# A change to a kernel

A Trainium2 kernel in Tile for eight cores. Each change is traced through the code before it is run; then its result is given, and at the end why.

## The inputs

From the reference program:

~~~python
D_MODEL = 1024
BATCH = 1
SEQ = 256
DEPTH = 2
HEAD_DIM = 64
H_A = 4
H_B = 4
H_C = 8
D_MIX = (H_A + H_B + H_C) * HEAD_DIM
IDX_HEADS = 8
IDX_DIM = 64
TOPK_MAX = 256
DILATIONS = ((128, 1), (512, 4), (2048, 16))
Q_BLOCK = 128
D_FF = 2816
N_MOD = 9
IN_COLS = 3 * D_MIX + IDX_HEADS * IDX_DIM + IDX_DIM + IDX_HEADS
EPS = 1e-6
kernel_name = 'hybrid_dsa_stickbreak_dilated_macaron_adaln'
_drawn_inputs = setup_float32
def setup_float32(seed: int = 0) -> dict:
    key = jax.random.key(0)
    ks = jax.random.split(key, 24)
    f32 = jnp.float32
    L, D = DEPTH, D_MODEL
    def nrm(k, shape, scale):
        return jax.random.normal(k, shape, f32) * scale
    def gain(k, shape):
        return 1.0 + 0.05 * jax.random.normal(k, shape, f32)
    return {
        'x': nrm(ks[0], (BATCH, SEQ, D), 1.0),
        'c': nrm(ks[1], (BATCH, D), 1.0),
        'w_ada': nrm(ks[2], (L, D, N_MOD * D), 0.5 * D ** -0.5),
        'b_ada': nrm(ks[3], (L, N_MOD * D), 0.02),
        'norm_ffn1': gain(ks[4], (L, D)),
        'w_gate1': nrm(ks[5], (L, D, D_FF), D ** -0.5),
        'w_up1': nrm(ks[6], (L, D, D_FF), D ** -0.5),
        'w_down1': nrm(ks[7], (L, D_FF, D), D_FF ** -0.5),
        'norm_mix': gain(ks[8], (L, D)),
        'w_in': nrm(ks[9], (L, D, IN_COLS), D ** -0.5),
        'qn_a': gain(ks[10], (L, HEAD_DIM)),
        'kn_a': gain(ks[11], (L, HEAD_DIM)),
        'qn_c': gain(ks[12], (L, HEAD_DIM)),
        'kn_c': gain(ks[13], (L, HEAD_DIM)),
        'g_out': gain(ks[14], (L, D_MIX)),
        'w_out': nrm(ks[15], (L, D_MIX, D), D_MIX ** -0.5),
        'norm_ffn2': gain(ks[16], (L, D)),
        'w_gate2': nrm(ks[17], (L, D, D_FF), D ** -0.5),
        'w_up2': nrm(ks[18], (L, D, D_FF), D ** -0.5),
        'w_down2': nrm(ks[19], (L, D_FF, D), D_FF ** -0.5),
    }
def setup_float32(seed=0):
    import zlib
    import numpy as np
    out = dict(_drawn_inputs(seed))
    spreads = {}
    factors = {'norm_ffn1': 3.479,
     'qn_a': 6.543,
     'kn_a': 7.548,
     'qn_c': 5.5,
     'kn_c': 6.939,
     'norm_ffn2': 4.286}
    for name, (base, spread) in spreads.items():
        noise = np.random.default_rng([zlib.crc32(name.encode()), seed]).standard_normal(out[name].shape)
        drawn = base * np.exp(spread * noise) if base else spread * noise
        out[name] = jnp.asarray(drawn.astype(out[name].dtype))
    for name, factor in factors.items():
        out[name] = (out[name] * factor).astype(out[name].dtype)
    return out
def setup_inputs():
    return {k: jnp.asarray(v).astype(jnp.bfloat16) for k, v in setup_float32(0).items()}
~~~

## The kernel

This version passes the check below. Parts that the changes do not touch are left out, as marked.

~~~python
import contextlib
import numpy as np
import concourse.bass as bass
from concourse import mybir
BF = mybir.dt.bfloat16
H16 = mybir.dt.float16
F32 = mybir.dt.float32
I32 = mybir.dt.int32
ALU = mybir.AluOpType
ACT = mybir.ActivationFunctionType
AX = mybir.AxisListType
GROUPS = [list(range(8))]
# ... lines 13 to 24 left out
        "norm_ffn2": (None, CORES),
        "w_gate1": (None, None, CORES),
        "w_up1": (None, None, CORES),
        "w_down1": (None, CORES, None),
        "w_gate2": (None, None, CORES),
        "w_up2": (None, None, CORES),
        "w_down2": (None, CORES, None),
        "w_out": (None, None, CORES),
    }
def _consts():
    slopes = np.exp2(-8.0 * np.arange(1, 13, dtype=np.float32) / 12).astype(np.float32)
    i = np.arange(12)
    sa, sc = slopes[i % 3 == 2], slopes[i % 3 != 2]
    T = np.arange(256)
    dist = (T[:, None] - T[None, :])
    causal = dist >= 0
    c = {}
    c["identf"] = np.eye(128, dtype=np.float32)
    c["ident16"] = np.eye(128, dtype=np.float16)
    blk = np.zeros((128, 128), np.float16)
    blk[:64, :64] = 1 / 64
# ... lines 46 to 52 stand in the diff
        return np.stack([hi, (b - hi.astype(np.float32)).astype(np.float16)], axis=-2)
    ba = np.zeros((8, 128, 256), np.float32)
    bc = np.zeros((8, 128, 384), np.float32)
    cnt = (dist <= 128) * 1 + (dist % 4 == 0) * 1 + (dist % 16 == 0) * 1
    cnt = np.where(causal, cnt, 0)
    lc = np.where(cnt > 0, np.log(np.maximum(cnt, 1)), NEG).astype(np.float32)
# ... lines 59 to 76 stand in the diff
    with tc.manual_schedule(engines={ET.PE, ET.DVE, ET.Activation, ET.SP}):
        _body(tc, ins, outs[0])
def _body(tc, ins, out):
    nc = tc.nc
    cn = {k: nc.inline_tensor(v, name="c_" + k) for k, v in _consts().items()}
    with contextlib.ExitStack() as es:
        pool = es.enter_context(tc.sbuf_pool(name="sb", bufs=1))
        rot = es.enter_context(tc.sbuf_pool(name="rot", bufs=1))
        ps = es.enter_context(tc.psum_pool(name="ps", bufs=1))
        def mm_tile(shape, dt=F32, name="mm"):
            return ps.tile(shape, dt, name=name, tag="mm", bufs=6)
        def sm_tile(shape, dt=F32, name="sm"):
            return ps.tile(shape, dt, name=name, tag="sm", bufs=2)
        def tmp(shape, dt, name, bufs=1):
            return rot.tile(shape, dt, name=name, tag=name, bufs=bufs)
        def mm(*a, **k):
            return nc.tensor.matmul(*a, **k)
        SYNC = mybir.DependencyInfo(mybir.DependencyClass.Sync, mybir.DependencyReason.DATA)
        chain = []
        todo = []
        def start(dst, src, after=None):
            i = nc.sync.dma_start(out=dst, in_=src)
# ... lines 99 to 103 left out
        def dma(dst, src):
            todo.append((dst, src))
        def issue(n=None, after=None):
            n = len(todo) if n is None else n
            for dst, src in todo[:n]:
                start(dst, src, after)
            del todo[:n]
# ... lines 111 to 115 left out
        def load_const(name, shape, src, dt):
            t = pool.tile(shape, dt, name=name)
            dma(t[:], src)
            return t
# ... lines 120 to 137 left out
        nc.sync.dma_start(out=ident16[:], in_=cn["ident16"][:, :])
# ... lines 139 to 142 left out
        nc.gpsimd.dma_start(out=rows[0:18, :], in_=bada[:, bass.ds(pidp * 128, 128)])
        pc_ = sm_tile([128, 1], name="pcond")
# ... lines 145 to 165 left out
        def load_heads(l, cols):
            for dst, off, idx in cols:
                dma(win[l][1][:, :, dst:dst + 64], ins["w_in"][l][:, bass.ds(idx * 64 + off, 64)].rearrange("(j p) f -> p j f", p=128))
        def load_v(l):
            load_heads(l, ((256, 512, hd), (320, 1864, hd), (384, 3144, pid)))
        def load_in(l, part):
            w = ins["w_in"][l]
            ti, th = win[l]
            if part == 0:
                s = w[:, 768:1352].rearrange("(j p) f -> p j f", p=128)
                for a in range(4):
                    dma(ti[:, 2 * a:2 * a + 2, 0:512], s[:, 2 * a:2 * a + 2, 0:512])
                load_heads(l, ((448, 1352, hd),))
            else:
                dma(ti[:, :, 576:648], w[:, 1280:1352].rearrange("(j p) f -> p j f", p=128))
                dma(ti[:, :, 512:576], w[:, bass.ds(hd * 64 + 1608, 64)].rearrange("(j p) f -> p j f", p=128))
                load_heads(l, ((0, 0, hd), (64, 2120, pid), (128, 256, hd), (192, 2632, pid)))
        def load_out(l):
            t = pool.tile([128, 12, 128], BF, name=f"wo{l}")
# ... lines 185 to 188 left out
        gu, wd, win, wo = {}, {}, {}, {}
        gu[0, 1] = load_gu(0, 1)
        issue(3)
        pid = nc.partition_id()
        hf = pid % 2
        hd = pid // 2
# ... lines 195 to 199 left out
        blk = load_const("blk", [128, 128], cn["blk"][:, :], H16)
# ... lines 201 to 217 left out
        def warm(n):
            t = mm_tile([128, 512], name="warm")
            for i in range(n):
                mm(t[:], lhsT=ident16[:], rhs=wz[:], start=True, stop=True)
        def exchange(dst, src, stream, **kw):
            with tc.collective(replica_groups=GROUPS, shared_outs=[dst], sems=1, stream=stream) as cc:
                (recv,) = cc.sems
                inc = cc.remote_dma_broadcast_einops(dst, src, remote_sem=recv, **kw)
                cc.wait_inc(recv, inc, acquire=[dst])
        def gather(dst, src, stream):
            exchange(dst, src, stream, repeat="R p f -> S p R f")
        def a2a(dst, src, stream):
            exchange(dst, src, stream, rearrange="R p S f -> S p R f")
# ... lines 231 to 239 left out
        def mods_send(l, ms, name):
            nm = len(ms)
            p = sm_tile([128, nm, 8], name="pm" + name)
# ... lines 243 to 250 left out
        def mods_recv(l, mr, nm, name, spans):
            red = pool.tile([128, nm], F32, name="red" + name)
            first = nc.vector.tensor_reduce(out=red[:], in_=mr[:].rearrange("p r m -> p m r"), axis=AX.X, op=ALU.add)
# ... lines 254 to 258 left out
        def gain_cols(l, s0, s1):
            nc.vector.scalar_tensor_tensor(out=gain[l][:, s0:s1], in0=md[l][:, 3 * s0 + 1:3 * s1 - 1:3], scalar=1.0,
                                           in1=colt[:, 18 + 2 * s0 + l:17 + 2 * s1 + l:2], op0=ALU.add, op1=ALU.mult)
# ... lines 262 to 266 left out
        def col_pay():
            return tmp([128, PW], H16, "pay", 4)
        xT = [pool.tile([128, 128], F32, name=f"xT{h}") for h in range(2)]
        xp = sm_tile([128, 256], BF, name="xp")
        for h in range(2):
            nc.tensor.transpose(xp[:, h * 128:(h + 1) * 128], x0[:, h, :], identb[:])
        rt = sm_tile([128, 32], BF, name="rt")
# ... lines 274 to 276 left out
        for h in range(2):
            nc.vector.tensor_copy(xT[h][:], xp[:, h * 128:(h + 1) * 128])
            sq0.append(tmp([128, 128], BF, "sq", 2))
            nc.scalar.activation(sq0[h][:], xT[h][:], ACT.Square)
        nc.vector.tensor_copy(colt[:], rt[:])
        nc.vector.tensor_copy(identf[:], ident16[:])
        pay0 = [col_pay() for _ in range(2)]
        def x_pre(l, s):
            pay = col_pay()
            nc.gpsimd.tensor_copy(pay[:, 128:130], md[l][:, 3 * s:3 * s + 1].to_broadcast([128, 2]))
            return pay
        def x_first(l, s, h, pay, dve=False):
            sq = tmp([128, 128], BF, "sq", 2)
            nc.scalar.activation(sq[:], xT[h][:], ACT.Square)
            if dve:
                nc.vector.tensor_scalar(out=pay[:, 0:128], in0=xT[h][:], scalar1=gain[l][:, s:s + 1], scalar2=None, op0=ALU.mult)
            else:
                nc.scalar.mul(pay[:, 0:128], xT[h][:], gain[l][:, s:s + 1])
            return pay, sq
        def x_send(ctx, h, rcv):
            pay, sq = ctx
            st = sm_tile([128, 1], name="st")
            mm(st[:], lhsT=sq[:], rhs=cst[:], start=True, stop=True)
            x = nc.vector.tensor_scalar(out=pay[:, 130:132].bitcast(F32), in0=st[:], scalar1=EPS / 8, scalar2=None, op0=ALU.add)
            gather(rcv[:, h].bitcast(I32), pay[:].bitcast(I32), "AB"[h])
            return x
        sh = {}
        def shift_cols(l):
            p = pool.tile([128, 2], H16, name=f"shp{l}")
            nc.vector.tensor_copy(p[:], md[l][:, 3:4].to_broadcast([128, 2]))
# ... lines 307 to 310 left out
        def residual(p, l, s, h):
            nc.vector.scalar_tensor_tensor(out=xT[h][:], in0=p, scalar=gates[l][:, s:s + 1], in1=xT[h][:], op0=ALU.mult, op1=ALU.add)
        def ffn(l, i, s, rcv, nxt, prev, loads=(0, 0, 0, 0, 0), hook=None, between=None):
            wg, wu = gu[l, i]
            d = wd[l, i]
            hid = [tmp([128, 3, 128], H16, "hid", 2) for _ in range(2)]
            rb = [None, None]
            def r_first(h):
                ms = tmp([128, 1], F32, "msf", 2)
                nc.vector.tensor_reduce(out=ms[:], in_=rcv[:, h, :, 130:132].bitcast(F32).rearrange("p k c -> p c k"), axis=AX.X, op=ALU.add)
# ... lines 321 to 324 left out
            def gu_mm(h, b, q):
                o, n = MB[b]
                m = 128 if h else 129
                P[h, b, q] = mm_tile([128, m], name="pgu")
# ... lines 329 to 331 left out
            def rbcast(h, rc):
                rp = sm_tile([128, 128], name="rp")
                mm(rp[:], lhsT=rc[:].to_broadcast([128, 128]), rhs=identf[:], start=True, stop=True)
# ... lines 335 to 352 left out
            def hidden(h, b):
                n = MB[b][1]
                nc.vector.scalar_tensor_tensor(out=hid[h][0:n, b, :], in0=T[h, b][0:n, 1, :], scalar=BC[b][0:n, 1:2],
                                               in1=SG[h, b][0:n, :], op0=ALU.add, op1=ALU.mult)
            def down(h):
                snd = tmp([128, 8, 128], H16, "snd", 2)
                p = [mm_tile([128, 2, 128], name="pd") for _ in range(4)]
                for b, (o, n) in enumerate(MB):
                    for r in range(8):
                        mm(p[r // 2][:, r % 2, :], lhsT=d[0:n, b, r * 128:(r + 1) * 128], rhs=hid[h][0:n, b, :],
                           start=(b == 0 and r % 2 == 0), stop=(b == 2), skip_group_check=True)
# ... lines 364 to 371 left out
            def finish(h, rs):
                if nxt is None:
                    def last():
                        po = mm_tile([128, 128], name="po")
# ... lines 376 to 385 left out
                def a():
                    acc = mm_tile([128, 128], name="acc")
                    for k in range(8):
                        mm(acc[:], lhsT=ident16[:], rhs=rs[:, k, :], start=(k == 0), stop=(k == 7))
                    pay = x_pre(nl, ns)
                    residual(acc[:], l, s, h)
                    box.append(x_first(nl, ns, h, pay, ns == 1 and h == 1))
# ... lines 393 to 414 left out
            if nxt is None:
                dgate = tmp([128, 128], H16, "dgate")
                nc.vector.tensor_scalar(out=dgate[:], in0=ident16[:], scalar1=gates[l][:, s:s + 1], scalar2=None, op0=ALU.mult)
# ... lines 418 to 434 left out
            g_evac(1, 2)
            gu_mm(1, 2, 1)
            issue(loads[3], fA[1]())
            hidden(1, 1)
            u_evac(1, 2)
            if i == 1:
                nc.scalar.preload_act_table_set("natural_log_exp_and_others")
            hidden(1, 2)
            end = finish(1, down(1))
            return end
        def diag(dst, n, col):
            nc.vector.tensor_scalar(out=dst, in0=ident16[0:n, 0:n], scalar1=col, scalar2=None, op0=ALU.mult)
        def rsqrt(dst, src, n, bias=0.0):
            t = tmp([128, n], F32, "ln", 2)
            nc.scalar.activation(t[:], src, ACT.Ln, bias=bias)
            nc.scalar.activation(dst, t[:], ACT.Exp, scale=-0.5)
        def mix(l, rm, nxt, prev, loads, hook, hook2):
            ti, th = win[l]
            rm_st = rm[:, :, :, 130:132].bitcast(F32)
            ms, rc = [None, None], [None, None]
# ... lines 455 to 464 stand in the diff
            def spread(h):
                rp = sm_tile([128, 128], name="rp2")
                mm(rp[:], lhsT=ms[h][:].to_broadcast([128, 128]), rhs=identf[:], start=True, stop=True)
                ln = tmp([128, 128], F32, "lnm", 2)
                nc.scalar.activation(ln[:], rp[:], ACT.Ln)
                nc.scalar.activation(rib[:, hs[h]], ln[:], ACT.Exp, scale=0.5)
                nc.scalar.activation(rbq[:, hs[h]], ln[:], ACT.Exp, scale=-0.5)
                nc.scalar.mul(msr[:, hs[h]], rp[:], EPS)
            def col_rc(h):
                rc[h] = tmp([128, 1], F32, "rc", 2)
                rsqrt(rc[h][:], ms[h][:], 1)
            def proj_kk(h, n):
                p = mm_tile([128, n], name="pkk")
                for j in range(8):
                    x = mm(p[:], lhsT=ti[:, j, 512:640], rhs=rm[:, h, j, 0:n], start=(j == 0), stop=False, skip_group_check=True)
                    if h == 1 and j == 0:
                        issue(loads[1], x)
                return p
            def proj_qk(h, n):
                p = mm_tile([128, 2, n], name="pqk")
                for q in range(2):
                    for j in range(8):
                        mm(p[:, q, :], lhsT=th[:, j, q * 128:q * 128 + 128], rhs=rm[:, h, j, 0:n],
                           start=(q == 0 and j == 0), stop=False, skip_group_check=True)
                return p
            def proj_v(h):
                for j in range(8):
                    mm(pv[:, h, :], lhsT=rm[:, h, j, 0:128], rhs=th[:, j, 256:448], start=(h == 0 and j == 0), stop=False, skip_group_check=True)
                rank1(pv[:, h, :], rib[0:1, hs[h]], br[:, 0:192])
            def rank1(dst, lhsT, rhs):
                mm(dst, lhsT=lhsT, rhs=rhs, start=False, stop=True, skip_group_check=True)
            KK = tmp([128, 256], H16, "KK")
            ki2 = tmp([128, 256], H16, "ki2")
            QK = tmp([128, 2, 256], H16, "QK")
            Q1, K1 = QK[:, 0, :], QK[:, 1, :]
            V = tmp([128, 2, 192], H16, "V")
            def evac_kk(h, p):
                nc.vector.tensor_mul(KK[:, hs[h]], p[:, 0:128], rbq[:, hs[h]])
                nc.vector.tensor_mul(ki2[0:64, hs[h]], p[64:128, 0:128], rbq[64:128, hs[h]])
            def evac_v(h):
                nc.scalar.mul(V[:, h, :], pv[:, h, :], rc[h][:])
            def norm_sq(p):
                sqk = tmp([128, 2, 128], BF, "sqk", 2)
                nc.scalar.activation(sqk[:], p[:, :, 0:128], ACT.Square)
                return sqk
            def norm_rs(h, sqk):
                pn = sm_tile([128, 2, 128], name="pn")
                mm(pn[:], lhsT=blk[:], rhs=sqk[:], start=True, stop=False, skip_group_check=True)
                for q in range(2):
                    mm(pn[:, q, :], lhsT=cmean[:], rhs=msr[:, hs[h]], start=False, stop=True, skip_group_check=True)
                nb = tmp([128, 2, 128], F32, "nb", 2)
                nc.scalar.activation(nb[:], pn[:], ACT.Ln)
                nc.scalar.activation(nb[:], nb[:], ACT.Exp, scale=-0.5)
                return nb
# ... lines 519 to 524 stand in the diff
                pb = mm_tile([128, 5], name="pb")
                for i in range(i0, i1):
                    w, o, n = QI[i]
                    for j in range(8):
                        mm(pb[0:n, i:i + 1], lhsT=w[:, j, o:o + n], rhs=sh[l][:, j, 0:1], start=(i == i0 and j == 0), stop=(j == 7), skip_group_check=True)
                m = min(i1, 4)
                nc.scalar.copy(bci[:, i0:m], pb[:, i0:m])
                if i1 == 5:
                    nc.scalar.copy(bci[0:64, 4:5], pb[0:64, 4:5])
            if l:
                shift_qi(0, 2)
            kA = proj_kk(0, 129)
            stats(0)
            bc = tmp([128, 3], F32, "bck")
            nc.scalar.copy(bc[:, 0:1], kA[:, 128:129])
            spread(0)
            qA = proj_qk(0, 129)
            nc.scalar.copy(bc[:, 1:3], qA[:, :, 128])
            bd = tmp([128, 3, 128], H16, "bdk")
            diag(bd[:, 0, :], 128, bc[:, 0:1])
            prev[0]()
# ... lines 546 to 560 stand in the diff
            br = tmp([1, 200], H16, "brow")
            def row(w, o, n, d):
                pbr = mm_tile([1, n], name="pbr")
                for j in range(8):
                    mm(pbr[:], lhsT=sh[l][:, j, 0:1], rhs=w[:, j, o:o + n], start=(j == 0), stop=(j == 7))
                nc.scalar.copy(br[:, d:d + n], pbr[:])
            row(ti, 640, 8, 192)
            col_rc(0)
            stats(1)
            norm_mul(0, qA, nbA)
            kB = proj_kk(1, 128)
# ... lines 572 to 595 stand in the diff
                    eng.tensor_scalar(out=wdg[:, h, :], in0=ident16[:], scalar1=wsel[:, h:h + 1], scalar2=None, op0=ALU.mult)
            wdiag((5, 7), nc.gpsimd)
            wdiag((0, 2), nc.vector)
# ... lines 599 to 606 stand in the diff
            wdiag((1, 3, 4, 6), nc.vector)
            rl = tmp([128, 8, 256], H16, "rl")
            for gp in range(2):
                pr = [mm_tile([128, 2, 256], name="pr") for _ in range(2)]
                for g in range(2):
                    for q in range(2):
                        ksrc = (ki2 if q == 0 else KK)[64 * q:64 * q + 64, :]
                        mm(pr[q][:, g, :], lhsT=qi[64 * q:64 * q + 64, 2 * gp + g, :], rhs=ksrc, start=True, stop=True)
                nc.vector.tensor_scalar(out=rl[:, 4 * gp:4 * gp + 3:2, :], in0=pr[0][:], scalar1=0.0, scalar2=None, op0=ALU.max)
                nc.scalar.activation(rl[:, 4 * gp + 1:4 * gp + 4:2, :], pr[1][:], ACT.Relu)
            psc = sm_tile([128, 256], name="psc")
            for i, h in enumerate((0, 2, 1, 3, 5, 7, 4, 6)):
                mm(psc[:], lhsT=wdg[:, h, :], rhs=rl[:, h, :], start=(i == 0), stop=(i == 7))
            S = tmp([128, 256], F32, "S")
            nc.vector.tensor_add(S[:], psc[:], idxmask[:])
            qB = proj_qk(1, 128)
            for q in range(2):
                rank1(qB[:, q, :], bd[:, 1 + q, :], rib[:, hs[1]])
# ... lines 625 to 637 stand in the diff
                    m8 = tmp([128, 8], F32, "m8", 2)
                    nc.vector.max(out=m8[:], in_=wk[:])
                    yield m8
                    if it < 7:
                        nwk = tmp([128, 256], F32, "wk", 2)
                        nc.vector.match_replace(out=nwk[:], in_to_replace=m8[:], in_values=wk[:], imm_value=-3.0e38)
                        wk = nwk
                        yield None
            tk = topk()
            def step(n):
                r = None
                for _ in range(n):
                    r = next(tk)
                return r
# ... lines 652 to 657 stand in the diff
            pa = mm_tile([128, 256], name="pa")
            for i in range(2):
                mm(pa[:], lhsT=ident16[:], rhs=biasa[:, i, :], start=(i == 0), stop=False, skip_group_check=True)
            pz = mm_tile([128, 256], name="pz")
            mm(pz[:], lhsT=ident16[:], rhs=maskb[:], start=True, stop=False)
            mm(pz[:], lhsT=qb[0:64, :], rhs=KK[0:64, ::-1], start=False, stop=True)
            zc = tmp([128, 256], F32, "tz")
            nc.scalar.activation(zc[:], pz[:], ACT.Relu, scale=-1.0, bias=zlim[:, 0:1])
            nc.scalar.activation(zc[:], zc[:], ACT.Exp, scale=-0.125, bias=zlim[:, 1:2])
            nc.scalar.activation(zc[:], zc[:], ACT.Ln, bias=1.0)
            uu = tmp([128, 256], F32, "uu")
# ... lines 669 to 675 stand in the diff
            col_rc(1)
            step(2)
            mx = tmp([128, 3], F32, "mx")
            lsum = tmp([128, 3], F32, "lsum")
            rls = tmp([128, 4], F32, "rls")
            pc = tmp([128, 384], H16, "pc")
            dg = tmp([128, 2, 128], H16, "dg")
            QB = ((0, 128), (128, 256))
            for q, (o, n) in enumerate(QB):
                nc.vector.tensor_reduce(out=mx[:, q:q + 1], in_=pl[:, o:o + n], axis=AX.X, op=ALU.max, negate=True)
            for q, (o, n) in enumerate(QB):
                nc.scalar.activation(pc[:, o:o + n], pl[:, o:o + n], ACT.Exp, bias=mx[:, q:q + 1], accum_out=lsum[:, q:q + 1])
            pp = tmp([128, 257], F32, "pp")
            nc.gpsimd.memset(pp[:, 0:1], 1.0)
            nc.vector.tensor_tensor_scan(out=pp[:, 1:257], data0=uu[:], data1=uu[:], initial=1.0, op0=ALU.mult, op1=ALU.bypass)
            ab = tmp([128, 256], H16, "ab")
            nc.gpsimd.tensor_tensor(out=ab[:, ::-1], in0=pp[:, 0:256], in1=pp[:, 1:257], op=ALU.subtract)
            evac_v(0)
            evac_v(1)
            rln = tmp([128, 2], F32, "rln")
            nc.scalar.activation(rln[:], lsum[:, 0:2], ACT.Ln)
            nc.scalar.activation(rls[:, 0:2], rln[:], ACT.Exp, scale=-1.0)
            step(4)
# ... lines 699 to 708 stand in the diff
            warm(2)
            ptb = tmp([128, 2, 128], H16, "ptb")
            nc.scalar.copy(ptb[:], pbt[:])
            pob = mm_tile([128, 192], name="pob")
            for b in range(2):
                mm(pob[64:128, 0:128], lhsT=V[:, b, 64:128], rhs=ptb[:, b, :], start=(b == 0), stop=(b == 1))
            pobq = sm_tile([128, 64], name="pobq")
# ... lines 716 to 722 stand in the diff
                mm(pct[:, 1 + b, :], lhsT=pc[:, 128 + b * 128:256 + b * 128], rhs=dg[:, 1, :], start=True, stop=True)
            warm(2)
            ptc = tmp([128, 3, 128], H16, "ptc")
            nc.scalar.copy(ptc[:], pct[:])
            poc = mm_tile([64, 256], name="poc")
            mm(poc[:, 0:128], lhsT=V[:, 0, 128:192], rhs=ptc[:, 0, :], start=True, stop=True)
            for b in range(2):
                mm(poc[:, 128:256], lhsT=V[:, b, 128:192], rhs=ptc[:, 1 + b, :], start=(b == 0), stop=(b == 1))
            pocq = sm_tile([128, 2, 64], name="pocq")
            mm(pocq[:, 0, :], lhsT=ptc[:, 0, :], rhs=V[:, 0, 128:192], start=True, stop=True)
            for b in range(2):
                mm(pocq[:, 1, :], lhsT=ptc[:, 1 + b, :], rhs=V[:, b, 128:192], start=(b == 0), stop=(b == 1))
            warm(4)
# ... lines 736 to 748 stand in the diff
            nc.vector.reciprocal(rls[:, 2:3], lsum[:, 2:3])
            pat = [mm_tile([128, 128], H16, name="pat") for _ in range(2)]
            for b in range(2):
                nc.tensor.transpose(pat[b][:], pac[:, b * 128:(b + 1) * 128], ident16[:])
            rlb = sm_tile([128, 64], name="rlb")
            for t in range(2):
                mm(rlb[64 * t:64 * t + 64, :], lhsT=rls[:, 2:3].to_broadcast([128, 64]), rhs=identf[:, 64 * t:64 * t + 64], start=True, stop=True)
            pta = [tmp([128, 128], H16, "pta", 2) for _ in range(2)]
            nc.vector.tensor_copy(pta[0][:], pat[0][:])
            nc.scalar.copy(pta[1][:], pat[1][:])
            nc.vector.tensor_scalar(out=rls[:, 3:4], in0=rls[:, 2:3], scalar1=1.0 / 16, scalar2=None, op0=ALU.mult)
            rlbs = tmp([128, 64], F32, "rlbs")
            nc.scalar.copy(rlbs[:], rlb[:])
            poaq = sm_tile([128, 64], name="poaq")
            for b in range(2):
                mm(poaq[:], lhsT=pta[b][:], rhs=V[:, b, 0:64], start=(b == 0), stop=(b == 1))
            poa = mm_tile([128, 64], name="poa")
# ... lines 766 to 783 stand in the diff
            ro = tmp([128, 6], F32, "ro")
            y3 = [tmp([128, 3, 128], H16, "y3", 2) for _ in range(2)]
# ... lines 786 to 803 stand in the diff
                for g in gs:
                    mm(pyt[h][:], lhsT=y3[h][:, g, :], rhs=ident16[:], start=(g == 0), stop=(g == 2))
            def scale_c(h):
                nc.scalar.mul(y3[h][:, 0, :], pyc[h][:], ro[:, h:h + 1])
            def scale_b(h):
                nc.vector.tensor_scalar(out=y3[h][:, 1, :], in0=pyb[h][:], scalar1=ro[:, 2 + h:3 + h], scalar2=None, op0=ALU.mult)
            heads_cb(0)
# ... lines 811 to 817 stand in the diff
            heads_a(0)
            heads_a(1)
            pays = [x_pre(nxt[0], nxt[1]) for _ in range(2)]
            nc.vector.tensor_scalar(out=y3[0][:, 2, :], in0=pya[0][:], scalar1=ro[:, 4:5], scalar2=None, op0=ALU.mult)
            nc.scalar.mul(y3[1][:, 2, :], pya[1][:], ro[:, 5:6])
            for h in range(2):
                pyt[h] = sm_tile([128, 128], name="pyt")
                join(h, (0, 1, 2))
            for h in range(2):
                residual(pyt[h][:], l, 1, h)
            if hook2:
                hook2(2, 3)
            else:
                warm(2)
            ctx = [x_first(nxt[0], nxt[1], h, pays[h]) for h in range(2)]
            x_send(ctx[0], 0, nxt[2])
            if hook2:
                hook2(3, 4)
            x_send(ctx[1], 1, nxt[2])
            if hook2:
                hook2(4, 5)
            table(ACT.Silu)
            warm(4)
# ... lines 841 to 843 left out
        for h in range(2):
            nc.vector.tensor_scalar(out=pay0[h][:, 0:128], in0=xT[h][:], scalar1=gain[0][:, 0:1], scalar2=None, op0=ALU.mult)
            x = nc.vector.tensor_copy(pay0[h][:, 128:130], md[0][:, 0:1].to_broadcast([128, 2]))
            x = x_send((pay0[h], sq0[h]), h, rcv)
        issue(6, x)
        warm(6)
        fin = pool.tile([128, 2, 8, 128], BF, name="fin")
        nop = (lambda: None, lambda: None)
        gcol = pool.tile([128, 4], F32, name="gcol")
        gam = pool.tile([128, 2], F32, name="gam")
        for dst, off, idx in ((0, 512, pid), (64, 256, hd)):
            nc.scalar.dma_start(out=rows[32:34, dst:dst + 64], in_=ins["g_out"][:, bass.ds(idx * 64 + off, 64)])
        for dst in (0, 64):
            nc.scalar.dma_start(out=rows[34:36, dst:dst + 64], in_=ins["g_out"][:, bass.ds(hd * 64, 64)])
# ... lines 858 to 860 left out
        def hook0():
            mrb = mods_send(0, [2, 3, 4], "b")
            rt2 = sm_tile([128, 32], BF, name="rt2")
            nc.tensor.transpose(rt2[:], rows[32:64, :], identb[32:64, 32:64])
            def post():
                nc.vector.tensor_copy(gcol[:], rt2[:, 0:4])
                colt2 = tmp([128, 4], F32, "colt2")
                nc.vector.tensor_copy(colt2[:], rt2[:, 4:8])
                nc.vector.scalar_tensor_tensor(out=gam[:], in0=colt2[:, 0:2], scalar=0.125, in1=colt2[:, 2:4], op0=ALU.mult, op1=ALU.mult)
# ... lines 870 to 874 left out
        def hook0b():
# ... lines 876 to 885 left out
        def hook1a(i0, i1):
            if i0 < 3:
                pmc[:] = [(sm_tile if i0 == 0 else mm_tile)([128, 5, 8], name="pmc")]
# ... lines 889 to 894 left out
        def between(m):
            p, ms_ = [], pool.tile([128, 8, 2], F32, name=f"me{m}")
            def piece(b):
                if b == 0:
                    p.append(sm_tile([128, 2, 8], name="pme"))
                mods_mms(1, range(m, m + 2), p[0], b, b + 1)
                if b == 1:
                    nc.scalar.copy(ms_[:], p[0][:].rearrange("p m b -> p b m"))
                    mrc.append(mods_a2a(ms_, 2, f"e{m}"))
            return piece
        def hook1():
            mods_recv(1, mrc[0], 5, "c", ((0, 5),))
            shift_cols(1)
            gain_cols(1, 0, 2)
            gate_cols(1, 0, 1)
        def hook2b():
            mods_recv(1, mrc[1], 2, "e", ((5, 7),))
            gate_cols(1, 1, 2)
        def hook2c():
            warm(2)
            def post():
                mods_recv(1, mrc[2], 2, "f", ((7, 9),))
                gain_cols(1, 2, 3)
                gate_cols(1, 2, 3)
            return post
        end = nop
        for l in range(2):
            rm = new_rcv(l, 1)
# ... lines 923 to 929 stand in the diff
                biasc = load_const("biasc", [128, 2, 384], cn["biasc"][bass.ds(pid, 1)].rearrange("o p s f -> (o p) s f"), H16)
                biasa = load_const("biasa", [128, 2, 256], cn["biasa"][bass.ds(pid, 1)].rearrange("o p s f -> (o p) s f"), H16)
                ada[1] = pool.tile([128, 9216], BF, name="ada1")
                for m in range(0, 9, 2):
# ... lines 934 to 940 stand in the diff
                win[1] = alloc_in(1)
                load_in(1, 1)
                load_in(1, 0)
                load_v(1)
                wo[1] = load_out(1)
            else:
                gu[1, 2] = load_gu(1, 2)
# ... lines 948 to 954 stand in the diff
            else:
                end = ffn(1, 2, 2, rcv2, None, nop)
                end[0]()
~~~

## The check

Each version is built for the chip and then run in the instruction-level simulator with its race detector on. The run must end, and the outputs must be finite and agree with the reference within bounds. A version can fail by a data race, a semaphore race, a deadlock, NaN or inf, wrong values, a read of memory that it has not written, or a refusal by the build. The simulator fills memory that was never written with NaN and refuses most reads of bytes that still belong to an earlier tile. Tile gives a tile its slot at its first write; tiles of one tag take their slots in the order in which the code first writes them, while other ready work may be reordered; a deadlock over slots is found when the kernel is built.

## Change 1, to the kernel above

~~~diff
--- before.py
+++ after.py
@@ -46,7 +46,8 @@
     blk[64:, 64:] = 1 / 64
     c["blk"] = blk
     im = np.where(causal, -T[None, :] * 1e-25, NEG).astype(np.float32)
-    c["idxmask"] = im.reshape(2, 128, 256)
+    own = [np.concatenate([np.arange(64) + h * 64, np.arange(64) + 128 + h * 64]) for h in range(2)]
+    c["idxmask"] = np.stack([im[own[h]] for h in range(2)])
     def split(b):
         b = np.maximum(b, -60000.0)
         hi = b.astype(np.float16)
@@ -59,18 +60,14 @@
     for r in range(8):
         h = r % 2
         full = np.where(causal, -sa[r // 2] * dist, NEG).astype(np.float32)
-        ba[r] = full[h * 128:(h + 1) * 128]
+        ba[r] = full[own[h]]
         full = np.where(cnt > 0, -sc[r] * dist, 0).astype(np.float32) + lc
         bc[r, :, 0:128] = full[0:128, 0:128]
         bc[r, :, 128:384] = full[128:256]
     c["biasa"] = split(ba)
     c["biasc"] = split(bc)
     mb = np.where(dist > 0, 0, -30000.0).astype(np.float16)[:, ::-1]
-    c["maskb"] = np.ascontiguousarray(mb).reshape(2, 128, 256)
-    hm = np.zeros((8, 128, 2), np.float32)
-    for r in range(8):
-        hm[r, :, r % 2] = 1.0
-    c["hmask"] = hm
+    c["maskb"] = np.stack([mb[own[h]] for h in range(2)])
     return c
 def kernel(tc, ins, outs):
     ET = mybir.EngineType
@@ -455,10 +452,16 @@
             rib = tmp([128, 256], H16, "rib")
             rbq = tmp([128, 256], F32, "rbq")
             msr = tmp([128, 256], BF, "msr")
-            qsl = bass.ds(hf * 128, 128)
+            osl = bass.ds(hf * 64, 64)
             hs = (slice(0, 128), slice(128, 256))
             def own(j):
-                return rm[:, bass.ds(hf, 1), j, 0:128].rearrange("p o t -> p (o t)")
+                return rm[:, :, j, osl]
+            def mine(t):
+                return t.rearrange("p (a t) -> p a t", a=2)[:, :, osl]
+            def part(t, f):
+                return t[:, bass.ds(hf * 64 + f * 128, 64)]
+            def two(t):
+                return t.rearrange("p (a t) -> p a t", a=2)
             def stats(h):
                 ms[h] = tmp([128, 1], F32, "ms", 2)
                 nc.vector.tensor_reduce(out=ms[h][:], in_=rm_st[:, h].rearrange("p k c -> p c k"), axis=AX.X, op=ALU.add)
@@ -519,6 +522,11 @@
             def norm_mul(h, p, nb):
                 nc.vector.scalar_tensor_tensor(out=QK[:, 0, hs[h]], in0=p[:, 0, 0:128], scalar=gam[:, l:l + 1], in1=nb[:, 0, :], op0=ALU.mult, op1=ALU.mult)
                 nc.vector.tensor_mul(QK[:, 1, hs[h]], p[:, 1, 0:128], nb[:, 1, :])
+            pqi = [mm_tile([128, 2, 128], name="pqi") for _ in range(2)]
+            def proj_qi(b, h):
+                for j in range(8):
+                    mm(pqi[b // 2][:, b % 2, h * 64:h * 64 + 64], lhsT=ti[:, j, b * 128:b * 128 + 128], rhs=rm[:, h, j, osl],
+                       start=(b % 2 == 0 and h == 0 and j == 0), stop=False, skip_group_check=True)
             QI = [(ti, b * 128, 128) for b in range(4)] + [(th, 448, 64)]
             bci = tmp([128, 5], F32, "bci")
             def shift_qi(i0, i1):
@@ -546,15 +554,16 @@
             rank1(kA[:, 0:128], bd[:, 0, :], rib[:, hs[0]])
             for q in range(2):
                 diag(bd[:, 1 + q, :], 128, bc[:, 1 + q:2 + q])
-            warm(2)
+            proj_qi(0, 0)
+            proj_qi(1, 0)
             issue(loads[0], prev[1]())
             for q in range(2):
                 rank1(qA[:, q, 0:128], bd[:, 1 + q, :], rib[:, hs[0]])
             sqA = norm_sq(qA)
-            if l:
-                warm(2)
-            else:
+            if not l:
                 shift_qi(0, 2)
+            proj_qi(2, 0)
+            proj_qi(3, 0)
             nbA = norm_rs(0, sqA)
             shift_qi(2, 5)
             evac_kk(0, kA)
@@ -572,24 +581,22 @@
             bi = tmp([128, 5, 128], H16, "bdi")
             for i, (w, o, n) in enumerate(QI):
                 diag(bi[0:n, i, 0:n], n, bci[0:n, i:i + 1])
-            pqi = [mm_tile([128, 2, 128], name="pqi") for _ in range(2)]
-            def proj_qi(b):
+            def bias_qi(b):
+                rank1(two(pqi[b // 2][:, b % 2, :]), bi[:, b, :], mine(rib[:]))
+            spread(1)
+            proj_qi(0, 1)
+            proj_qi(1, 1)
+            pwi = sm_tile([64, 2, 8], name="pwi")
+            for f in range(2):
                 for j in range(8):
-                    mm(pqi[b // 2][:, b % 2, :], lhsT=ti[:, j, b * 128:b * 128 + 128], rhs=own(j), start=(b % 2 == 0 and j == 0), stop=False, skip_group_check=True)
-            def bias_qi(b):
-                rank1(pqi[b // 2][:, b % 2, :], bi[:, b, :], rib[:, qsl])
-            spread(1)
-            proj_qi(0)
-            proj_qi(1)
-            pwi = sm_tile([128, 8], name="pwi")
-            for j in range(8):
-                mm(pwi[:], lhsT=own(j), rhs=ti[:, j, 640:648], start=(j == 0), stop=False)
-            mm(pwi[:], lhsT=rib[0:1, qsl], rhs=br[:, 192:200], start=False, stop=True)
+                    mm(pwi[:, f, :], lhsT=rm[:, f, j, osl], rhs=ti[:, j, 640:648], start=(f == 0 and j == 0), stop=False, skip_group_check=True)
+                rank1(pwi[:, f, :], part(rib[0:1, :], f), br[:, 192:200])
             rank1(kB[:], bd[:, 0, :], rib[:, hs[1]])
             bias_qi(0)
             bias_qi(1)
             wsel = tmp([128, 8], F32, "wsel")
-            nc.vector.tensor_copy(wsel[:], pwi[:])
+            for f in range(2):
+                nc.vector.tensor_copy(wsel[64 * f:64 * f + 64, :], pwi[:, f, :])
             wdg = tmp([128, 8, 128], H16, "wdg")
             def wdiag(hh, eng):
                 for h in hh:
@@ -599,8 +606,8 @@
             evac_kk(1, kB)
             qi = tmp([128, 4, 128], H16, "qi")
             nc.scalar.copy(qi[:, 0:2], pqi[0][:])
-            proj_qi(2)
-            proj_qi(3)
+            proj_qi(2, 1)
+            proj_qi(3, 1)
             bias_qi(2)
             bias_qi(3)
             nc.scalar.copy(qi[:, 2:4], pqi[1][:])
@@ -625,13 +632,13 @@
             sqB = norm_sq(qB)
             pqb = sm_tile([128, 128], name="pqb")
             for j in range(8):
-                mm(pqb[0:64, :], lhsT=th[:, j, 448:512], rhs=own(j), start=(j == 0), stop=False)
-            mm(pqb[0:64, :], lhsT=bi[0:64, 4, 0:64], rhs=rib[0:64, qsl], start=False, stop=True)
+                mm(two(pqb[0:64, :]), lhsT=th[:, j, 448:512], rhs=own(j), start=(j == 0), stop=False)
+            mm(two(pqb[0:64, :]), lhsT=bi[0:64, 4, 0:64], rhs=mine(rib[0:64, :]), start=False, stop=True)
             row(th, 256, 192, 0)
             qbr = tmp([128, 128], F32, "qbr")
             nc.scalar.copy(qbr[0:64, :], pqb[0:64, :])
             qb = tmp([128, 128], H16, "qb")
-            nc.gpsimd.tensor_tensor(out=qb[0:64, :], in0=qbr[0:64, :], in1=rbq[0:64, qsl], op=ALU.mult)
+            nc.gpsimd.tensor_tensor(out=two(qb[0:64, :]), in0=two(qbr[0:64, :]), in1=mine(rbq[0:64, :]), op=ALU.mult)
             def topk():
                 wk = S
                 for it in range(8):
@@ -652,6 +659,8 @@
             nbB = norm_rs(1, sqB)
             step(5)
             norm_mul(1, qB, nbB)
+            q1o = tmp([64, 128], H16, "q1o")
+            nc.gpsimd.tensor_copy(two(q1o[:]), mine(Q1[0:64, :]))
             pl = mm_tile([128, 384], name="pl")
             for i in range(2):
                 mm(pl[:], lhsT=ident16[:], rhs=biasc[:, i, :], start=(i == 0), stop=False, skip_group_check=True)
@@ -669,7 +678,7 @@
             nc.scalar.activation(uu[:], zc[:], ACT.Exp, scale=-1.0)
             mm(pl[:, 0:128], lhsT=Q1[64:128, 0:128], rhs=K1[64:128, 0:128], start=False, stop=True, skip_group_check=True)
             mm(pl[:, 128:384], lhsT=Q1[64:128, 128:256], rhs=K1[64:128, :], start=False, stop=True, skip_group_check=True)
-            mm(pa[:], lhsT=Q1[0:64, qsl], rhs=K1[0:64, :], start=False, stop=True, skip_group_check=True)
+            mm(pa[:], lhsT=q1o[:], rhs=K1[0:64, :], start=False, stop=True, skip_group_check=True)
             pv = mm_tile([128, 2, 192], name="pv")
             proj_v(0)
             proj_v(1)
@@ -699,10 +708,9 @@
             for q in range(2):
                 diag(dg[:, q, :], 128, rls[:, q:q + 1])
             post = hook() if hook else warm(2)
-            pay = tmp([128, 264], H16, "payo")
+            pay = tmp([128, 262], H16, "payo")
             nc.gpsimd.memset(pay[64:128, 128:256], 0.0)
             sqo = tmp([128, 64], F32, "sqo", 2)
-            sto = tmp([128, 4], F32, "sto")
             pbt = mm_tile([128, 2, 128], H16, name="pbt")
             for b in range(2):
                 nc.tensor.transpose(pbt[:, b, :], ab[:, b * 128:(b + 1) * 128], ident16[:])
@@ -716,7 +724,7 @@
             for b in range(2):
                 mm(pobq[:], lhsT=ptb[:, b, :], rhs=V[:, b, 64:128], start=(b == 0), stop=(b == 1))
             nc.scalar.mul(pay[64:128, 0:128], pob[64:128, 0:128], gcol[64:128, l:l + 1])
-            nc.scalar.activation(sqo[:], pobq[:], ACT.Square, scale=1.0 / 16, accum_out=sto[:, 2:3])
+            nc.scalar.activation(sqo[:], pobq[:], ACT.Square, scale=1.0 / 16, accum_out=pay[:, 260:262].bitcast(F32))
             pct = mm_tile([128, 3, 128], name="pct")
             mm(pct[:, 0, :], lhsT=pc[:, 0:128], rhs=dg[:, 0, :], start=True, stop=True)
             for b in range(2):
@@ -736,13 +744,12 @@
             nc.scalar.mul(pay[0:64, 0:256], poc[:], gcol[0:64, l:l + 1])
             for h in range(2):
                 nc.scalar.activation(sqo[:], pocq[:, h, :], ACT.Square, scale=512.0 ** -0.5, accum_out=pay[:, 256 + 2 * h:258 + 2 * h].bitcast(F32))
-            nc.gpsimd.tensor_tensor(out=pay[:, 260:264].bitcast(F32), in0=sto[:, 2:3].to_broadcast([128, 2]), in1=hmask[:], op=ALU.mult)
             m8 = step(4)
             mb = tmp([128, 256], F32, "mb")
             nc.vector.tensor_scalar(out=mb[:], in0=S[:], scalar1=m8[:, 7:8], scalar2=NEG, op0=ALU.is_lt, op1=ALU.mult)
             la2 = tmp([128, 256], F32, "la2")
             nc.vector.tensor_tensor_reduce(out=la2[:], in0=pa[:], in1=mb[:], scale=-1.0, scalar=3.0e38, op0=ALU.add, op1=ALU.min, accum_out=mx[:, 2:3])
-            oc = pool.tile([128, 8, 264], H16, name=f"oc{l}", tag="oc")
+            oc = pool.tile([128, 8, 262], H16, name=f"oc{l}", tag="oc")
             gather(oc[:].bitcast(I32), pay[:].bitcast(I32), "A")
             pac = tmp([128, 256], H16, "pac")
             nc.scalar.activation(pac[:], la2[:], ACT.Exp, bias=mx[:, 2:3], scale=-1.0, accum_out=lsum[:, 2:3])
@@ -766,18 +773,16 @@
             for t in range(2):
                 for b in range(2):
                     mm(poa[64 * t:64 * t + 64, :], lhsT=V[:, b, 0:64], rhs=pta[b][:, 64 * t:64 * t + 64], start=(b == 0), stop=(b == 1))
-            pay2 = tmp([128, 68], H16, "pay2")
-            nc.scalar.activation(sqo[:], poaq[:], ACT.Square, scale=rls[:, 3:4], accum_out=sto[:, 3:4])
-            nc.vector.scalar_tensor_tensor(out=pay2[:, 0:64], in0=poa[:], scalar=gcol[:, 2 + l:3 + l], in1=rlbs[:], op0=ALU.mult, op1=ALU.mult)
-            x = nc.vector.tensor_tensor(out=pay2[:, 64:68].bitcast(F32), in0=sto[:, 3:4].to_broadcast([128, 2]), in1=hmask[:], op=ALU.mult)
-            od = pool.tile([128, 8, 68], H16, name=f"od{l}", tag="od")
+            pay2 = tmp([128, 66], H16, "pay2")
+            nc.scalar.activation(sqo[:], poaq[:], ACT.Square, scale=rls[:, 3:4], accum_out=pay2[:, 64:66].bitcast(F32))
+            x = nc.vector.scalar_tensor_tensor(out=pay2[:, 0:64], in0=poa[:], scalar=gcol[:, 2 + l:3 + l], in1=rlbs[:], op0=ALU.mult, op1=ALU.mult)
+            od = pool.tile([128, 8, 66], H16, name=f"od{l}", tag="od")
             gather(od[:].bitcast(I32), pay2[:].bitcast(I32), "B")
             issue(loads[2], x)
             if hook2:
                 hook2(0, 2)
-                warm(3)
             else:
-                warm(4)
+                warm(1)
             if post:
                 post()
             so = tmp([128, 6], F32, "so")
@@ -786,18 +791,24 @@
             pyc = [mm_tile([128, 128], name="pyc") for _ in range(2)]
             pyb = [mm_tile([128, 128], name="pyb") for _ in range(2)]
             pya = [mm_tile([128, 128], name="pya") for _ in range(2)]
-            nc.vector.tensor_reduce(out=so[:, 0:4], in_=oc[:, :, 256:264].bitcast(F32).rearrange("p k c -> p c k"), axis=AX.X, op=ALU.add)
+            def own_sum(c, src):
+                for h in range(2):
+                    for f in range(2):
+                        nc.vector.tensor_reduce(out=so[64 * f:64 * f + 64, c + h:c + h + 1],
+                                                in_=src[64 * h:64 * h + 64, f:8:2, :].bitcast(F32).rearrange("p k c -> p c k"), axis=AX.X, op=ALU.add)
+            nc.vector.tensor_reduce(out=so[:, 0:2], in_=oc[:, :, 256:260].bitcast(F32).rearrange("p k c -> p c k"), axis=AX.X, op=ALU.add)
+            own_sum(2, oc[:, :, 260:262])
             rsqrt(ro[:, 0:4], so[:, 0:4], 4, epsc[:, 0:1])
             def heads_cb(h):
                 for k in range(8):
                     mm(pyc[h][:], lhsT=oc[0:64, k, hs[h]], rhs=wo[l][0:64, k, :], start=(k == 0), stop=(k == 7))
-                    if k % 2 == 0:
-                        mm(pyb[h][:], lhsT=oc[64:128, k + h, 0:128], rhs=wo[l][64:128, 4 + k // 2, :], start=(k == 0), stop=(k == 6))
+                    f = k % 2
+                    mm(pyb[h][64 * f:64 * f + 64, :], lhsT=oc[64:128, k, 64 * h:64 * h + 64], rhs=wo[l][64:128, 4 + k // 2, :], start=(k < 2), stop=(k > 5))
             def heads_a(h):
                 for kk in range(4):
-                    for t in range(2):
-                        w = wo[l][0:64, 8 + kk, :] if t == 0 else wo[l][64:128, kk, :]
-                        x = mm(pya[h][64 * t:64 * t + 64, :], lhsT=od[64 * t:64 * t + 64, 2 * kk + h, 0:64], rhs=w, start=(kk == 0), stop=(kk == 3))
+                    w = wo[l][64:128, kk, :] if h else wo[l][0:64, 8 + kk, :]
+                    for f in range(2):
+                        x = mm(pya[h][64 * f:64 * f + 64, :], lhsT=od[64 * h:64 * h + 64, 2 * kk + f, 0:64], rhs=w, start=(kk == 0), stop=(kk == 3))
                 return x
             pyt = [None, None]
             def join(h, gs):
@@ -811,7 +822,7 @@
             heads_cb(1)
             scale_b(0)
             scale_c(0)
-            nc.vector.tensor_reduce(out=so[:, 4:6], in_=od[:, :, 64:68].bitcast(F32).rearrange("p k c -> p c k"), axis=AX.X, op=ALU.add)
+            own_sum(4, od[:, :, 64:66])
             rsqrt(ro[:, 4:6], so[:, 4:6], 2, epsc[:, 0:1])
             scale_b(1)
             scale_c(1)
@@ -923,7 +934,6 @@
             end = ffn(l, 1, 0, rcv, (l, 1, rm), end, (0, 0, 7, 0, 3) if l == 0 else (3, 2, 4, 1, 0), hook0 if l == 0 else hook2b, between(7) if l else None)
             if l == 0:
                 load_ada(0, 5, 7)
-                hmask = load_const("hmask", [128, 2], cn["hmask"][bass.ds(pid, 1)].rearrange("o p f -> (o p) f"), F32)
                 idxmask = load_const("idxmask", [128, 256], cn["idxmask"][bass.ds(hf, 1)].rearrange("o p f -> (o p) f"), F32)
                 load_ada(0, 7, 9)
                 maskb = load_const("maskb", [128, 256], cn["maskb"][bass.ds(hf, 1)].rearrange("o p f -> (o p) f"), H16)
@@ -934,7 +944,7 @@
                     load_ada(1, m, min(m + 2, 9))
                 wo[0] = load_out(0)
                 gu[0, 2] = load_gu(0, 2)
-                n1 = len(todo) - 12
+                n1 = len(todo) - 11
                 wd[0, 2] = load_down(0, 2)
                 gu[1, 1] = load_gu(1, 1)
                 wd[1, 1] = load_down(1, 1)
@@ -948,7 +958,7 @@
                 wd[1, 2] = load_down(1, 2)
                 n1 = None
             rcv2 = new_rcv(l, 2)
-            mix(l, rm, (l, 2, rcv2), end, (10, n1, 4) if l == 0 else (0, None, 0), hook0b if l == 0 else hook2c, hook1a if l == 0 else None)
+            mix(l, rm, (l, 2, rcv2), end, (9, n1, 4) if l == 0 else (0, None, 0), hook0b if l == 0 else hook2c, hook1a if l == 0 else None)
             if l == 0:
                 rcv = new_rcv(1, 0)
                 end = ffn(0, 2, 2, rcv2, (1, 0, rcv), nop, (3, 1, 4, 1, 0), hook1, between(5))
~~~

### Trace

**Step 1. The hunks, in order.**
- `_consts`: `own` lists query rows `h*64..` and `128+h*64..`. `idxmask`, `ba` and `maskb` are taken by those rows, and `hmask` goes.
- `mix` helpers: `qsl` goes; `osl`, `mine`, `part` and `two` come, and `own` changes.
- `pqi` (tag "mm", 6 slots) moves up, and `proj_qi(b, h)` works one token half at a time.
- Calls for half 0 replace two `warm(2)`; calls for half 1 stay at the old places. `bias_qi` uses `mine(rib[:])`.
- `pwi` becomes `[64, 2, 8]` (tag "sm"); `wsel` is filled by two copies.
- `pqb` and `qb` take two-part views. `q1o` is new, a GpSimd copy.
- `payo` and `oc` shrink to 262, `pay2` and `od` to 66; `sto` goes.
- `own_sum`, `heads_cb` and `heads_a` regroup; warm counts change.
- Load counts: `n1` uses 11, `loads[0]` is 9.

**Step 2. Load bookkeeping.** Does dropping `hmask` shift which DMAs are issued? Let the old list have T items at the `n1` line. The old version issued 10 and then T-12, leaving 2. The new list has T-1; it issues 9 and then (T-1)-11 = T-12, again leaving 2. Since `hmask` stood ahead of `idxmask`, the boundaries stay on the same items provided it lay in the first batch, as the 10 to 9 change implies. Both printed readers of `hmask` are removed.

**Step 3. Is `ti[:, j, 0:512]` written before the earlier `proj_qi(0, 0)`?** For l=1 the earlier line `shift_qi(0, 2)` runs before `kA` and reads `ti` columns 0 to 255 for every j. Each `ti` DMA of `load_in(l, 0)` brings all 512 columns for two values of j, so all four were issued already. For l=0 the first use now stands before `issue(loads[0], prev[1]())`, whereas `shift_qi(0, 2)` stood after it. Whether the l=0 DMAs are in that batch depends on left-out lines; nothing printed shows that they are. This remains open.

`rm[:, 0]` is already read by `proj_kk(0, 129)`, so half 0 has a tracked writer.

**Step 4. Written bits of `pqi`.** Each tile is 2×128 fp32, 1 KiB, in its own bank.
- (b=0, h=0, j=0) has `start` and clears the bank over four quadrants. It writes columns 0..63.
- (1,0) writes 128..191 with bits clear, so it overwrites at j=0 and adds afterwards.
- (0,1) writes 64..127, and (1,1) writes 192..255, likewise clear first.
- b=2 starts `pqi[1]` in the same way.

The PSUM page's rule of one `first_mm` per bank with disjoint columns is met. `bias_qi` follows `spread(1)`, adds on `[128, 2, 64]` against `mine(rib[:])`, and touches only written columns. Column `h*64+t` is token `h*128+hf*64+t`, matching `own`.

**Step 5. Can the longer life of `pqi` exhaust six "mm" slots?** At l=0 the sequence is `kA`, `qA`, `pqi[0]`, possibly an `acc` from `prev[1]()`, `pb`, `pqi[1]`, a second `pb`, `pbr`, `kB`. `acc` is drained by `residual`; each `pb` is drained by its copies. `kA` leaves at `evac_kk(0, kA)`, and `qA` at `norm_mul(0, qA, nbA)`, before `kB`. At the second `pb` the held set is `kA`, `qA`, both `pqi` and that `pb`, five, plus one being drained. None of those drains waits on a later matmul: `evac_kk(0)` needs `rbq` from `spread(0)` and the rank1 already issued. Slots come from a free pool, so `kB` needs no particular slot. `pr` comes after both copies into `qi`. No cycle forms.

**Step 6. `pwi`.** The f=0, j=0 matmul (M=64) clears quadrants 0 and 1 of the bank; f=1 writes columns 8..15 with bits clear and then adds. `part(rib[0:1, :], f)` is `[1, 64]` and `br[:, 192:200]` is `[1, 8]`, so the output is `[64, 8]`. `row(ti, 640, 8, 192)` wrote those `br` bytes. The copies go from partitions 0..63 to `64*f`, covering all 128 of `wsel`. Each has a single PSUM input, so the Vector page's two-input hang clause does not apply.

**Step 7. `q1o` and `qb`.** Both `norm_mul` calls precede the copy in code order, so Q1 is whole. The copy reads and writes SBUF only, which is legal for GpSimd. `q1o[:]` is K=64, M=128, starting at partition 0 like `K1[0:64, :]`. The rows of `pa` follow `own`, as `biasa` does; the rows of `pz` follow `maskb`. For `pqb`, `two(pqb[0:64, :])` and `own(j)` are both 2×64.

**Step 8. Payload bytes.** `pay` is 524 bytes per partition, 131 int32. Columns 0..255 have writers on both partition halves, the zero memset included. 256..259 come from the C sums, and 260..261 from the B `accum_out` at byte 520, 4-byte aligned. `pay2` is 132 bytes: 0..63 by DVE, 64..65 by ACT. Both writers precede the gather in code. No unwritten byte is sent.

**Step 9. `own_sum`, by hand.** For h=1, f=0: input `src[64:128, 0:8:2, :]`, ranks 0, 2, 4, 6, output `so[0:64, c+1]`. A sender with hf=0 keeps tokens 128..191 in partitions 64..127, which are local rows 0..63 of half 1. Correct. For f=1 the offset is 260+262 = 522 halves, even, and the step of 524 halves is 262 fp32, so the bitcast holds. `od` has offset 64+66f and step 132, also even. All four (h, f) pairs fill both columns over 128 partitions before `rsqrt`.

**Step 10. Output matmuls.** `heads_cb`: k=0 and k=1 start in quadrants 0-1 and 2-3 separately, so neither clears the other; k=2..7 add, with stops at 6 and 7. The columns `64h..64h+63` of rank k land at rows `64f`, f=k%2. Weight block `4+k//2` is the head of rank k. All `pyb` matmuls use row tile 64, so different row tiles never meet in that bank. `pyc` has another bank.

`heads_a`: `poa` puts half t at partitions `64t`. Hence h=1 reads `od[64:128, 2*kk+f]` with `wo[l][64:128, kk, :]`, whose rows match; the old code paired that weight with the same head kk. Each `pya[h]` uses one row tile.

**Step 11. Remaining places.** `issue(loads[2], x)` now waits on a DVE instruction that still exists. The removed `warm` calls feed no reader. SBUF growth is one 256-byte row against shrunken tiles.

**Step 12. Weighing.** No fault follows from the printed lines. The riskiest new access is the early l=0 read of `ti[:, j, b*128:...]`, whose DMA issue point is left out. At l=1 the older `shift_qi(0, 2)` closes it. The token permutation is closed by `own` agreeing with `osl`, `own_sum` and the two head loops. A pass is forecast; the residual doubt is a read of unwritten `ti` at l=0.

Verdict before the run: it passes the check (chance of passing: 85 in 100).

### Result

The version passed the check.

## Why change 1 passed

A near version read memory that it had not written, or went out of bounds:

~~~text
concourse.bass_interp.WorkerFailure: Worker process crashed during simulation: 1 (exit code 1), 2 (exit code 1), 3 (exit code 1), 4 (exit code 1), 5 (exit code 1), 6 (exit code 1), 7 (exit code 1), 8 (exit code 1)
Worker 1 raised RuntimeError: Attempt to read data for sbuf tensor wh1_611 (id: 100) accessed memory that's uninitialized
(The other workers' errors are in this exception's `raised`, and on stderr.)
~~~

From that version to this one:

~~~diff
--- before.py
+++ after.py
@@ -945,5 +945,5 @@
                 wo[0] = load_out(0)
                 gu[0, 2] = load_gu(0, 2)
-                n1 = len(todo) - 12
+                n1 = len(todo) - 11
                 wd[0, 2] = load_down(0, 2)
                 gu[1, 1] = load_gu(1, 1)
~~~

The place that the near version breaks is a count kept by hand. The rule comes from the code: `issue(n)` starts the first n entries of `todo` and deletes them, so every later batch boundary depends on how many entries the earlier calls took.

Dropping `hmask` removes one entry. With T entries in the old list at the `n1` line, the old counts took 10 and T-12, leaving 2 of those T. The new list holds T-1. The passing version takes 9 and (T-1)-11 = T-12, again leaving 2, so each later batch, `4`, then `(3, 1, 4, 1, 0)`, then `(3, 2, 4, 1, 0)`, starts on the same load as before.

The near version differs only in `n1 = len(todo) - 12`. It takes 9 and T-13 and leaves 3, so every later batch starts and ends one load earlier in the list, until layer 1's `mix` flushes the list at `issue(loads[1], x)` with `None`. The message reports a read of `wh1_611`, uninitialized. That is likely layer 1's `win[1][1]`; likely the slipped entry is the `load_heads(l, ((448, 1352, hd),))` load, read by `shift_qi(2, 5)` ahead of that flush. The message names neither the reading instruction nor the columns, and `alloc_in`, `load_gu` and `load_down` are left out.

`n1 = len(todo) - 11` keeps it right.

On a chip. No chip run of this version is shown, and a pass in the simulator leaves that open.

The trace in hindsight. Step 2 decided it: "T-12, again leaving 2" recounts exactly, and it is the balance that the near version breaks by one. It did not follow a mismatch forward to a layer 1 reader, and it rested partly on `hmask` lying in the first batch, inferred from the 10 to 9 change.

Step 12 ranked another place as riskiest, the layer 0 read of `ti` left open in step 3 because the issue point is in left-out lines. The pass settles that doubt for the simulator: those bytes were written before the read. Step 5's slot argument is settled too, since the build found no deadlock.

To carry over. When a change removes or adds an entry in a load queue drained by literal counts, add up every count that crosses the entry, including one taken from `len(todo)`, and check that the remainder is unchanged; a slip of one can surface a layer later as an unwritten read.
